# A change to a kernel

A Trainium2 kernel in Tile. Each change is traced through the code before it is run; then its result is given, and at the end why.

## The inputs

From the reference program:

~~~python
D_MODEL = 2048
BATCH = 1
SEQ = 256
DEPTH = 1
SSM_EXPAND = 2
SSM_D_INNER = SSM_EXPAND * D_MODEL
SSM_HEAD_DIM = 64
SSM_HEADS = SSM_D_INNER // SSM_HEAD_DIM
SSM_GROUPS = 8
SSM_STATE = 128
SSM_CONV = 4
SSM_CHUNK = 256
SSM_CONV_DIM = SSM_D_INNER + 2 * SSM_GROUPS * SSM_STATE
ATTN_HEADS = 16
ATTN_HEAD_DIM = 128
ATTN_D = ATTN_HEADS * ATTN_HEAD_DIM
MOBA_BLOCK = 256
MOBA_TOPK = 3
Q_CHUNK = 16
N_BRANCH = 2
COL_SIZES = (SSM_D_INNER, SSM_CONV_DIM, SSM_HEADS, ATTN_D, ATTN_D, ATTN_D, ATTN_D, N_BRANCH * D_MODEL)
IN_COLS = sum(COL_SIZES)
EPS = 1e-6
NEG = -1e30
kernel_name = "hybrid_ssd_moba_gated_block"
_drawn_inputs = setup_inputs
def setup_inputs(seed: int = 0) -> dict:
    key = jax.random.key(seed)
    ks = jax.random.split(key, 16)
    f32 = jnp.float32
    x = jax.random.normal(ks[0], (BATCH, SEQ, D_MODEL), f32)
    norm_w = 1.0 + 0.02 * jax.random.normal(ks[1], (DEPTH, D_MODEL), f32)
    w_in = jax.random.normal(ks[2], (DEPTH, D_MODEL, IN_COLS), f32) * D_MODEL ** -0.5
    conv_w = jax.random.normal(ks[3], (DEPTH, SSM_CONV, SSM_CONV_DIM), f32) * SSM_CONV ** -0.5
    conv_b = 0.02 * jax.random.normal(ks[4], (DEPTH, SSM_CONV_DIM), f32)
    dt0 = jnp.exp(jax.random.uniform(ks[5], (DEPTH, SSM_HEADS), f32, math.log(1e-3), math.log(1e-1)))
    dt_bias = dt0 + jnp.log(-jnp.expm1(-dt0))
    A_log = jnp.log(jax.random.uniform(ks[6], (DEPTH, SSM_HEADS), f32, 1.0, 16.0))
    D_skip = 1.0 + 0.1 * jax.random.normal(ks[7], (DEPTH, SSM_HEADS), f32)
    ssm_norm_w = 1.0 + 0.02 * jax.random.normal(ks[8], (DEPTH, SSM_D_INNER), f32)
    w_ssm_proj = jax.random.normal(ks[9], (DEPTH, SSM_D_INNER, D_MODEL), f32) * SSM_D_INNER ** -0.5
    w_attn_proj = jax.random.normal(ks[10], (DEPTH, ATTN_D, D_MODEL), f32) * ATTN_D ** -0.5
    gate_bias = 0.02 * jax.random.normal(ks[11], (DEPTH, N_BRANCH * D_MODEL), f32)
    w_out = jax.random.normal(ks[12], (DEPTH, D_MODEL, D_MODEL), f32) * D_MODEL ** -0.5
    final_norm_w = 1.0 + 0.02 * jax.random.normal(ks[13], (D_MODEL,), f32)
    return {"x": x, "norm_w": norm_w, "w_in": w_in, "conv_w": conv_w, "conv_b": conv_b,
            "dt_bias": dt_bias, "A_log": A_log, "D_skip": D_skip, "ssm_norm_w": ssm_norm_w,
            "w_ssm_proj": w_ssm_proj, "w_attn_proj": w_attn_proj, "gate_bias": gate_bias,
            "w_out": w_out, "final_norm_w": final_norm_w}
def setup_inputs(seed=0):
    import zlib
    import numpy as np
    out = dict(_drawn_inputs(seed))
    spreads = {}
    factors = {'norm_w': 3.597,
     'conv_b': 15.048,
     'ssm_norm_w': 84.922,
     'gate_bias': 8.0,
     'final_norm_w': 21.41,
     'D_skip': 64.0}
    for name, (base, spread) in spreads.items():
        noise = np.random.default_rng([zlib.crc32(name.encode()), seed]).standard_normal(out[name].shape)
        drawn = base * np.exp(spread * noise) if base else spread * noise
        out[name] = __import__('jax').numpy.asarray(drawn.astype(out[name].dtype))
    for name, factor in factors.items():
        out[name] = (out[name] * factor).astype(out[name].dtype)
    return out
~~~

## The kernel

This version passes the check below. Lines that stand in the diff are not repeated here, as marked.

~~~python
from contextlib import ExitStack
import numpy as np
import concourse.bass as bass
import concourse.tile as tile
from concourse import mybir
from concourse._compat import with_exitstack
from concourse.masks import make_identity
F32 = mybir.dt.float32
F32R = mybir.dt.float32r
AF = mybir.ActivationFunctionType
OP = mybir.AluOpType
P = 128
S = 256
D = 2048
KT = D // P
DI = 4096
NG = 8
HEADS = 64
HPG = HEADS // NG
# ... lines 20 to 28 stand in the diff
C_B = C_X + 4096
C_C = C_B + 1024
C_DT = 10240
C_Q = C_DT + HEADS
C_K = C_Q + 2048
C_V = C_K + 2048
C_GA = C_V + 2048
C_GS = C_GA + 2048
C_GT = C_GS + 2048
def stream():
    out = []
    def proj(name, i, *pieces):
# ... lines 41 to 57 stand in the diff
        for j in (jj, jj + 1):
            proj("gs", j, (C_GS + j * 512, 512))
        for j in (jj, jj + 1):
            sp(NG // 2 - 1, j)
    for u in range(4):
        for n, c in (("q", C_Q), ("k", C_K), ("v", C_V), ("ga", C_GA)):
            proj(n, u, (c + u * 512, 512))
    for jj in (0, 2):
        for j in (jj, jj + 1):
            proj("gt", j, (C_GT + j * 512, 512))
        for j in (jj, jj + 1):
            out.append(("ap", j, "w_attn_proj", [(j * 512, 512)], 0, D))
    for j in range(4):
        out.append(("wo", j, "w_out", [(j * 512, 512)], 0, D))
    return out
def chunks():
    out = []
    for b, (_, _, _, pieces, _, rows) in enumerate(stream()):
        cols = sum(n for _, n in pieces)
        per = CH // cols
        out += [(b, k, per, cols) for k in range(0, rows // P, per)]
    return out
def pack(mats):
    parts = []
    for _, _, m, pieces, row, rows in stream():
        w = mats[m]
        block = [w[row : row + rows, c : c + n] for c, n in pieces]
        block = block[0] if len(block) == 1 else np.concatenate(block, axis=1)
        cols = block.shape[1]
        per = CH // cols
        block = block.reshape(rows // (P * per), per, P, cols).transpose(0, 2, 1, 3)
        parts.append(block.reshape(-1, P, CH))
    return np.concatenate(parts, axis=0)
@with_exitstack
def hybrid_block(
    ctx: ExitStack,
    tc: tile.TileContext,
    wpk: bass.AP,
# ... lines 96 to 101 stand in the diff
):
    nc = tc.nc
    ctx.enter_context(tc.manual_schedule())
    cpool = ctx.enter_context(tc.tile_pool(name="cpool", bufs=1))
    wpool = ctx.enter_context(tc.tile_pool(name="wpool", bufs=LA + 1))
    hpool = ctx.enter_context(tc.tile_pool(name="hpool", bufs=1))
    apool = ctx.enter_context(tc.tile_pool(name="apool", bufs=4))
    pool = ctx.enter_context(tc.tile_pool(name="pool", bufs=1))
    dpool = ctx.enter_context(tc.tile_pool(name="dpool", bufs=1, space=bass.MemoryType.DRAM))
    ps_acc = ctx.enter_context(tc.tile_pool(name="ps_acc", bufs=2, space=bass.MemoryType.PSUM))
    ps_sm = ctx.enter_context(tc.tile_pool(name="ps_sm", bufs=4, space=bass.MemoryType.PSUM))
    def big(name, tag, dtype=F32):
        return pool.tile([P, 4, S], dtype, tag=tag, name=name, bufs=BUFS[tag])
    def small(name):
        return ps_sm.tile([P, 512], F32, tag="sm", name=name)
    blocks = stream()
    cks = chunks()
# ... lines 119 to 125 stand in the diff
        o += n
        return colt[:, o - n : o]
    nw = colsl(16)
    cw = colsl(192).rearrange("p (t k) -> p t k", k=4)
    cb = colsl(48)
# ... lines 131 to 142 stand in the diff
        nc.gpsimd.affine_select(
            out=mask[:, c0 : c0 + P], in_=mask[:, c0 : c0 + P], pattern=[[1, P]],
            compare_op=OP.is_ge, fill=0.0, base=0, channel_multiplier=-1,
        )
    amask = cpool.tile([P, 384], F32, name="amask")
    nc.gpsimd.memset(amask, 0.0)
    for c0 in (0, 256):
        nc.gpsimd.affine_select(
            out=amask[:, c0 : c0 + P], in_=amask[:, c0 : c0 + P], pattern=[[-1, P]],
            compare_op=OP.is_ge, fill=NEG, base=0, channel_multiplier=1,
# ... lines 153 to 159 stand in the diff
    def load(n):
# ... lines 161 to 201 stand in the diff
                cs = slice(c * P, (c + 1) * P)
                for i in range(per):
                    k = k0 + i
                    ah, al = operand(name, row // P + k)
                    mm(dst, wh[:, i, cs], ah, k == 0 and c % 2 == 0, False)
                    mm(dst, wh[:, i, cs], al, False, False)
                    mm(dst, wl[:, i, cs], ah, False, k == last_k)
    for i in range(4):
        xt.append(big("xt", "xs" if i < 2 else "cumb"))
# ... lines 211 to 233 stand in the diff
                nc.vector.scalar_tensor_tensor(
# ... lines 235 to 270 stand in the diff
        some = False
        for t in list(queue[:heads]):
            some = True
            try:
                next(t)
            except StopIteration:
# ... lines 277 to 286 stand in the diff
            nc.gpsimd.affine_select(
# ... lines 288 to 333 stand in the diff
        for d in (1, 2, 3):
            nc.vector.scalar_tensor_tensor(
                dst[:, d:], u[:, : S - d], cw[:, ct, 3 - d : 4 - d], dst[:, d:], op0=OP.mult, op1=OP.add
            )
    def bc_task(g, acc):
        bc = pool.tile([P, 2, S], F32, tag="bc", name="bc")
        for i in range(2):
            tap(bc[:, i], acc[:, i * S : (i + 1) * S], 32 + 8 * i + g)
        for i in range(2):
# ... lines 343 to 348 stand in the diff
        nc.tensor.matmul(pcb[:, S:384], bc[:, 0, P:], bc[:, 1, P:], start=False, stop=True, skip_group_check=True)
        yield
        cbm = pool.tile([P, 384], F32, tag="s", name="cbm", bufs=2)
        nc.vector.tensor_mul(cbm, pcb[:, :384], mask)
        wk["cbm", g] = cbm
    def x_task(g, acc):
        xs = big("xs", "xs")
        for i in range(4):
            tap(xs[:, i], acc[:, i * S : (i + 1) * S], 4 * g + i)
        for i in range(4):
            conv(xs[:, i], acc[:, i * S : (i + 1) * S], 4 * g + i)
            if i < 3:
                yield
        ssd.append(ssd_task(g, xs))
    def ssd_task(g, xs):
        nc.scalar.activation(xs, xs, AF.Silu)
        cB = []
        for i in range(2):
            t = big("cumb", "cumb")
# ... lines 368 to 373 stand in the diff
        def xtr(t):
            px[t] = small("px")
            for i in range(4):
                nc.tensor.transpose(px[t][:, i * P : (i + 1) * P], xs[:, i, t * P : (t + 1) * P], ident)
        def xmul(t):
            nc.vector.tensor_tensor(
                xd[:, t].rearrange("p (h c) -> p h c", h=HPG),
                px.pop(t).rearrange("p (h c) -> p h c", h=HPG),
                dt_tok[:, t, g * HPG : (g + 1) * HPG].rearrange("p (h o) -> p h o", o=1).broadcast_to([P, HPG, 64]),
                op=OP.mult,
            )
        y = big("y", "y")
        cbm = wk.pop(("cbm", g))
        es = {}
        yps = {}
        def decay(p):
            e = es[p] = pool.tile([P, 2, 384], F32, tag="e", name="e", bufs=3)
            for j in range(2):
                h = 2 * p + j
                hh = g * HPG + h
                cbr = cB[h // 4][:, h % 4]
                for st, sl, dst in ((0, slice(0, S), slice(0, S)), (1, slice(P, S), slice(S, 384))):
                    nc.vector.tensor_scalar(
                        e[:, j, dst], cbr[:, sl], pc_tok[:, st, hh : hh + 1], 0.0, op0=OP.subtract, op1=OP.max
                    )
            nc.scalar.activation(e, e, AF.Exp, scale=-1.0)
        def emul(p):
            e = es[p]
            nc.vector.tensor_mul(e, e, cbm.rearrange("p (o l) -> p o l", o=1).broadcast_to([P, 2, 384]))
        def ymm(p):
            e = es.pop(p)
            if p % 2 == 0:
                yps[p // 2] = small("yp")
            yp = yps[p // 2][:, (p % 2) * S : (p % 2 + 1) * S]
            for st in range(2):
                for j in range(2):
                    h = 2 * p + j
                    r = slice(j * 64, (j + 1) * 64)
                    nc.tensor.matmul(
                        yp[r, st * P :], xd[:, st, h * 64 : (h + 1) * 64],
                        e[:, j, :S] if st == 0 else e[:, j, S:384],
                        start=(st == 0 and p % 2 == 0), stop=(st == 1), skip_group_check=True,
                    )
        def yev(q):
            yp = yps.pop(q)
            for i in (2 * q, 2 * q + 1):
                nc.vector.scalar_tensor_tensor(
                    y[:, i], xs[:, i], dsk[:, 4 * g + i : 4 * g + i + 1], yp[:, (i % 2) * S : (i % 2 + 1) * S],
                    op0=OP.mult, op1=OP.add,
                )
        xtr(0)
        decay(0)
        yield
        xmul(0)
        xtr(1)
        emul(0)
        yield
        xmul(1)
        decay(1)
        yield
        ymm(0)
        emul(1)
        decay(2)
        yield
        ymm(1)
        emul(2)
        decay(3)
        yield
        yev(0)
        ymm(2)
        emul(3)
        yield
        ymm(3)
        yield
        yev(1)
        yield
        while ("z", g) not in wk:
            yield
        sz = wk.pop(("z", g))
# ... lines 453 to 472 stand in the diff
        yield
        nc.vector.tensor_sub(lo, y, hi.bitcast(F32))
        y_hi[g], y_lo[g] = hi, lo
    SC = 128.0 ** -0.5
    def head_task(u, h, q, k, v, og):
        if h == 1:
            for _ in range(3):
                yield
        ps = small("ps")
        nc.tensor.matmul(ps[:, :P], q[:, h, :P], k[:, h, :P], start=True, stop=True, skip_group_check=True)
        nc.tensor.matmul(ps[:, P:384], q[:, h, P:], k[:, h, :], start=False, stop=True, skip_group_check=True)
        yield
        s = pool.tile([P, 384], F32, tag="s", name="s", bufs=2)
        m = pool.tile([P, 8], F32, name="m", bufs=2)
        nc.vector.tensor_add(s, ps[:, :384], amask)
        nc.vector.reduce_max(m[:, 0:1], s[:, :P], axis=mybir.AxisListType.X)
        nc.vector.reduce_max(m[:, 1:2], s[:, P:], axis=mybir.AxisListType.X)
        nc.vector.tensor_scalar(m[:, 2:4], m[:, 0:2], -SC, None, op0=OP.mult)
        nc.scalar.activation(s[:, :P], s[:, :P], AF.Exp, bias=m[:, 2:3], scale=SC, accum_out=m[:, 4:5])
        nc.scalar.activation(s[:, P:], s[:, P:], AF.Exp, bias=m[:, 3:4], scale=SC, accum_out=m[:, 5:6])
        yield
        yield
        nc.vector.reciprocal(m[:, 6:8], m[:, 4:6])
        nc.vector.tensor_scalar(s[:, :P], s[:, :P], m[:, 6:7], None, op0=OP.mult)
        nc.vector.tensor_scalar(s[:, P:], s[:, P:], m[:, 7:8], None, op0=OP.mult)
        yield
        pp = small("pp")
        for i in range(3):
            nc.tensor.transpose(pp[:, i * P : (i + 1) * P], s[:, i * P : (i + 1) * P], ident)
        yield
        p = pool.tile([P, 384], F32, tag="e", name="p", bufs=3)
        nc.scalar.copy(p, pp[:, :384])
        yield
        po = small("po")
        hs = slice(h * P, (h + 1) * P)
        nc.tensor.matmul(po[:, :S], v[:, 0, hs], p[:, : 2 * P], start=True, stop=False, skip_group_check=True)
        nc.tensor.matmul(po[:, P:S], v[:, 1, hs], p[:, 2 * P :], start=False, stop=True, skip_group_check=True)
        yield
        while ("ga", u) not in wk:
            yield
        nc.vector.tensor_mul(og[:, h], po[:, :S], wk["ga", u][:, h])
        if h == 3:
            yield
            hi = apool.tile([P, 4, S], F32R, tag="ahi", name="ahi")
            lo = apool.tile([P, 4, S], F32R, tag="alo", name="alo")
            nc.scalar.copy(hi, og)
            yield
            nc.vector.tensor_sub(lo, og, hi.bitcast(F32))
            o_hi[u], o_lo[u] = hi, lo
    def flat(t):
# ... lines 523 to 529 stand in the diff
            )
            nc.scalar.activation(t, t, AF.Silu)
# ... lines 532 to 538 stand in the diff
        for c in range(4):
            nc.scalar.activation(sig[:, c], acc[:, c * S : (c + 1) * S], AF.Sigmoid, bias=gb[:, j0 + c : j0 + c + 1])
        wk[name, j] = sig
        yield
    def sp_task(i, acc):
        part, j = i
        if "mix" not in wk:
            wk["mix"] = mpool.tile([P, KT, S], F32, tag="mix", name="mix")
        m = flat(wk["mix"][:, 4 * j : 4 * j + 4])
        if part == 0:
            nc.scalar.copy(m, acc)
        else:
            nc.vector.tensor_add(m, acc, m)
        if part == DI // QR - 1:
            yield
            nc.vector.tensor_mul(m, m, flat(wk.pop(("gs", j))))
        yield
    def qkv_task(name, u, acc):
        t = big(name, {"q": "xs", "k": "cumb", "v": "z", "ga": "xd"}[name])
        if name == "ga":
            nc.scalar.activation(flat(t), acc, AF.Silu)
        else:
            nc.scalar.copy(flat(t), acc)
        wk[name, u] = t
        if name == "v":
            v = flat(t).rearrange("p (a b) -> p a b", a=2)
            og = big("og", "y")
            attn.extend(head_task(u, h, wk["q", u], wk["k", u], v, og) for h in range(4))
        yield
    def ap_task(j, acc):
        m = flat(wk["mix"][:, 4 * j : 4 * j + 4])
        sig = flat(wk.pop(("gt", j)))
        nc.vector.tensor_mul(sig, acc, sig)
        nc.vector.tensor_add(m, m, sig)
        m_hi[j] = big("m_hi", ("xs", "xs", "z", "z")[j], F32R)
        m_lo[j] = big("m_lo", ("cumb", "cumb", "xd", "y")[j], F32R)
        nc.scalar.copy(flat(m_hi[j]), m)
        yield
        nc.vector.tensor_sub(flat(m_lo[j]), m, flat(m_hi[j]).bitcast(F32))
        if j == 3:
            xr = mpool.tile([P, 2, D], F32, tag="mix", name="xr")
            nc.gpsimd.dma_start(xr, x.rearrange("(t p) d -> p t d", p=P))
# ... lines 581 to 599 stand in the diff
        elif name == "z":
            t = z_task(i, acc)
        elif name in ("gs", "gt"):
            t = gate_task(name, i, acc)
        elif name == "sp":
            t = sp_task(i, acc)
        elif name == "ap":
            t = ap_task(i, acc)
        elif name == "wo":
            t = wo_task(i, acc)
        else:
            t = qkv_task(name, i, acc)
        evac.append(t)
# ... lines 613 to 622 stand in the diff
        name, i, _, _, _, rows = blocks[b]
# ... lines 624 to 655 stand in the diff
    nc.vector.tensor_scalar(a, ss, 1.0 / n, EPS, op0=OP.mult, op1=OP.add)
    nc.scalar.activation(r, a, AF.Sqrt)
    return a, r
def rstd_newton(nc, out, a, r):
    nc.vector.reciprocal(out, r)
    nc.vector.tensor_mul(r, out, out)
    nc.vector.scalar_tensor_tensor(r, r, -0.5, a, op0=OP.mult, op1=OP.mult)
    nc.vector.scalar_tensor_tensor(out, r, 1.5, out, op0=OP.add, op1=OP.mult)
def kernel(**inputs):
    import concourse.bacc as bacc
    from concourse.bass_utils import run_bass_kernel_spmd
    f = {k: np.asarray(v) for k, v in inputs.items()}
    def per_tile(v):
        return np.ascontiguousarray(v.reshape(-1, P).T)
    wpk = pack({m: f[m][0] for m in ("w_in", "w_ssm_proj", "w_attn_proj", "w_out")})
    x = np.ascontiguousarray(f["x"][0])
    xT = np.ascontiguousarray(x.reshape(S, KT, P).transpose(2, 1, 0))
    cw = np.ascontiguousarray(f["conv_w"][0].reshape(4, 48, P).transpose(2, 1, 0)).reshape(P, 192)
    cols = np.concatenate(
        [
            per_tile(f["norm_w"][0]), cw, per_tile(f["conv_b"][0]),
            per_tile(np.repeat(f["D_skip"][0], 64)), per_tile(f["ssm_norm_w"][0]), per_tile(f["gate_bias"][0]),
# ... lines 678 to 687 stand in the diff
        nc.dram_tensor(n, a.shape, mybir.dt.from_np(a.dtype), kind="ExternalInput").ap() for n, a in arrays.items()
    ]
    args.append(nc.dram_tensor("out", (S, D), F32, kind="ExternalOutput").ap())
    with tile.TileContext(nc) as tc:
        hybrid_block(tc, *args)
    r = run_bass_kernel_spmd(nc, [arrays], core_ids=[0])
    return r.results[0]["out"].reshape(1, S, D)
~~~

## The check

Each version is built for the chip and then run in the instruction-level simulator with its race detector on. The run must end, and the outputs must be finite and agree with the reference within bounds. A version can fail by a data race, a semaphore race, a deadlock, NaN or inf, wrong values, a read of memory that it has not written, or a refusal by the build. The simulator fills memory that was never written with NaN and refuses most reads of bytes that still belong to an earlier tile. Tile gives a tile its slot at its first write; tiles of one tag take their slots in the order in which the code first writes them, while other ready work may be reordered; a deadlock over slots is found when the kernel is built.

## Change 1, to the kernel above

~~~diff
--- before.py
+++ after.py
@@ -20,9 +20,10 @@
 AH = 16
 EPS = 1e-6
 PF, LA = 8, 3
-BUFS = {"xs": 2, "cumb": 2, "z": 2, "xd": 1, "y": 1, "sig": 2}
+BUFS = {"xs": 2, "cumb": 2, "z": 3, "xd": 1, "y": 1, "sig": 2}
 NEG = -1e30
 CH = 1024
+WARM = 12
 QR = 1024
 C_Z = 0
 C_X = 4096
@@ -41,17 +42,17 @@
         out.append((name, i, "w_in", list(pieces), 0, D))
     def sp(part, j):
         out.append(("sp", (part, j), "w_ssm_proj", [(j * 512, 512)], part * QR, QR))
-    proj("z", 0, (C_Z, 512))
-    proj("dt", 0, (C_DT, P))
+    for g in (0, 1):
+        proj("z", g, (C_Z + g * 512, 512))
     for g in range(NG):
         proj("bc", g, (C_B + g * P, P), (C_C + g * P, P))
         proj("x", g, (C_X + g * 512, 512))
+        if 1 < g + 1 < NG:
+            proj("z", g + 1, (C_Z + (g + 1) * 512, 512))
         part, half = divmod(g - 3, 2)
         if part >= 0:
             sp(part, 2 * half)
             sp(part, 2 * half + 1)
-        if g + 1 < NG:
-            proj("z", g + 1, (C_Z + (g + 1) * 512, 512))
     for j in (2, 3):
         sp((NG - 3) // 2, j)
     for jj in (0, 2):
@@ -96,6 +97,7 @@
     xT: bass.AP,
     x: bass.AP,
     cols: bass.AP,
+    wdt: bass.AP,
     head: bass.AP,
     fw: bass.AP,
     out: bass.AP,
@@ -119,7 +121,7 @@
     NCK = len(cks)
     NCOL = 16 + 48 * 4 + 48 + 32 + 32 + 32
     colt = cpool.tile([P, NCOL], F32, name="colt")
-    nc.gpsimd.dma_start(colt, cols)
+    nc.scalar.dma_start(colt, cols)
     o = 0
     def colsl(n):
         nonlocal o
@@ -131,12 +133,17 @@
     dsk = colsl(32)
     snw = colsl(32)
     gb = colsl(32)
-    hd = cpool.tile([HEADS, 2], F32, name="hd")
-    nc.gpsimd.dma_start(hd, head)
+    hd = cpool.tile([P, 2, HEADS], F32, name="hd")
+    nc.gpsimd.dma_start(hd, bass.AP(tensor=head.tensor, offset=head.offset, ap=[[0, P], [1, 2 * HEADS]]))
     ident = cpool.tile([P, P], F32, name="ident")
     make_identity(nc, ident)
     ones = cpool.tile([P, P], F32, name="ones")
-    nc.gpsimd.memset(ones, 1.0)
+    nc.vector.memset(ones, 1.0)
+    warm = cpool.tile([P, 1], F32, name="warm")
+    nc.scalar.activation(warm, ones[:, 0:1], AF.Sqrt)
+    pw = small("pw")
+    for _ in range(WARM):
+        nc.tensor.matmul(pw[:, :P], ones, ones, start=True, stop=True)
     mask = cpool.tile([P, 384], F32, name="mask")
     nc.gpsimd.memset(mask, 1.0)
     for c0 in (0, 256):
@@ -153,7 +160,7 @@
         )
     dt_tok = cpool.tile([P, 2, HEADS], F32, name="dt_tok")
     pc_tok = cpool.tile([P, 2, HEADS], F32, name="pc_tok")
-    ssq = cpool.tile([P, 2, 4], F32, name="ssq")
+    ssq = cpool.tile([P, 2, 5], F32, name="ssq")
     h_hi = hpool.tile([P, KT, S], F32R, name="h_hi")
     h_lo = hpool.tile([P, KT, S], F32R, name="h_lo")
     raws, his, los = {}, {}, {}
@@ -161,41 +168,48 @@
         if n < NCK:
             raws[n] = wpool.tile([P, CH], F32, tag="raw", name="raw", bufs=6)
             nc.sync.dma_start(raws[n], wpk[n])
+    def part(n, which, bufs):
+        if NCK - 8 <= n < NCK - 4:
+            return apool.tile([P, CH], F32R, tag="a" + which, name="a" + which)
+        return wpool.tile([P, CH], F32R, tag="w" + which, name="w" + which, bufs=bufs)
     def split_hi(n):
         if n < NCK:
-            his[n] = wpool.tile([P, CH], F32R, tag="whi", name="whi", bufs=LA + 2)
+            his[n] = part(n, "hi", LA + 2)
             nc.scalar.copy(his[n], raws[n])
     def split_lo(n):
         if n < NCK:
-            los[n] = wpool.tile([P, CH], F32R, tag="wlo", name="wlo", bufs=LA + 1)
+            los[n] = part(n, "lo", LA + 1)
             nc.vector.tensor_sub(los[n], raws.pop(n), his[n].bitcast(F32))
     xt, hp_hi, hp_lo = [], [], []
     y_hi, y_lo = {}, {}
     o_hi, o_lo = {}, {}
     m_hi, m_lo = {}, {}
     def operand(name, k, sl=slice(0, S)):
-        for names, hi, lo in ((("z0", "dt"), hp_hi, hp_lo), (("sp",), y_hi, y_lo), (("ap",), o_hi, o_lo), (("wo",), m_hi, m_lo)):
-            if name in names:
+        for of, hi, lo in (("first", hp_hi, hp_lo), ("sp", y_hi, y_lo), ("ap", o_hi, o_lo), ("wo", m_hi, m_lo)):
+            if name == of:
                 return hi[k // 4][:, k % 4, sl], lo[k // 4][:, k % 4, sl]
         return h_hi[:, k, sl], h_lo[:, k, sl]
-    def matmuls(n, acc):
+    def matmuls(n, acc, spans=((0, 0, 512), (1, 0, 512)), keep=False):
         b, k0, per, ncol = cks[n]
         name, i, _, _, row, rows = blocks[b]
-        name = "z0" if (name, i) == ("z", 0) else name
+        name = "first" if b < 2 else name
         last_k = rows // P - 1
-        wh = his.pop(n).rearrange("p (k c) -> p k c", k=per)
-        wl = los.pop(n).rearrange("p (k c) -> p k c", k=per)
+        wh = his[n].rearrange("p (k c) -> p k c", k=per)
+        wl = los[n].rearrange("p (k c) -> p k c", k=per)
+        if not keep:
+            del his[n], los[n]
         def mm(dst, a, bb, start, stop):
             nc.tensor.matmul(dst, a, bb, start=start, stop=stop, skip_group_check=True)
         if name in ("v", "wo"):
-            for t in range(2):
-                dst = acc[:, t * 512 : (t + 1) * 512]
+            for t, c0, c1 in spans:
+                at = 0 if keep else t * 512
+                dst = acc[:, at : at + c1 - c0]
                 for i in range(per):
                     k = k0 + i
                     ah, al = operand(name, row // P + k, slice(t * P, (t + 1) * P))
-                    mm(dst, ah, wh[:, i], k == 0, False)
-                    mm(dst, ah, wl[:, i], False, False)
-                    mm(dst, al, wh[:, i], False, k == last_k)
+                    mm(dst, ah, wh[:, i, c0:c1], k == 0, False)
+                    mm(dst, ah, wl[:, i, c0:c1], False, False)
+                    mm(dst, al, wh[:, i, c0:c1], False, k == last_k)
         else:
             for c in range(ncol // P):
                 dst = acc[:, c * S : (c + 1) * S]
@@ -211,23 +225,30 @@
         hp_hi.append(apool.tile([P, 4, S], F32R, tag="ahi", name="hp_hi"))
         hp_lo.append(apool.tile([P, 4, S], F32R, tag="alo", name="hp_lo"))
     mpool = ctx.enter_context(tc.tile_pool(name="mpool", bufs=1))
-    xtok = mpool.tile([P, 2, D], F32, tag="mix", name="xtok")
     for n in range(8):
         ks = slice(n % 2 * 2, n % 2 * 2 + 2)
         nc.sync.dma_start(xt[n // 2][:, ks], xT[:, 2 * n : 2 * n + 2])
         if n < 6:
             load(n)
-        if n == 3:
-            for t in range(2):
-                nc.sync.dma_start(xtok[:, t], x[t * P : (t + 1) * P])
+    wd = big("wd", "xd").rearrange("p a b -> p (a b)").rearrange("p (k c) -> p k c", c=HEADS)
+    nc.gpsimd.dma_start(wd, wdt)
     for n in range(6, PF):
         load(n)
+    sq = {}
     def first_hi(n):
         if n < 8:
             for k in (2 * n, 2 * n + 1):
                 nc.scalar.activation(
                     hp_hi[k // 4][:, k % 4], xt[k // 4][:, k % 4], AF.Identity, scale=nw[:, k : k + 1]
                 )
+    total = pool.tile([P, 2, S], F32, tag="y", name="total", bufs=1)
+    def first_sq(n):
+        if n < 8:
+            sq[n] = pool.tile([P, 2, S], F32, tag="sig", name="sq", bufs=BUFS["sig"]) if n else total
+            nc.scalar.activation(sq[n], xt[n // 2][:, n % 2 * 2 : n % 2 * 2 + 2], AF.Square)
+    def first_sum(n):
+        if 0 < n < 8:
+            nc.vector.tensor_add(total, total, sq.pop(n))
     def first_lo(n):
         if n < 8:
             for k in (2 * n, 2 * n + 1):
@@ -235,36 +256,58 @@
                     hp_lo[k // 4][:, k % 4], xt[k // 4][:, k % 4], nw[:, k : k + 1],
                     hp_hi[k // 4][:, k % 4].bitcast(F32), op0=OP.mult, op1=OP.subtract,
                 )
+    pss = small("pss")
+    def token_sums(dst, src):
+        for t in range(2):
+            nc.tensor.matmul(
+                dst[:, t : t + 1], src[:, t * P : (t + 1) * P], ones[:, 0:1], start=(t == 0), stop=True,
+                skip_group_check=True,
+            )
+    def bcast(dst, col):
+        dg = pool.tile([P, 2, P], F32, name="dg")
+        for t in range(2):
+            nc.vector.tensor_scalar(dg[:, t], ident, col[:, t : t + 1], None, op0=OP.mult)
+        yield
+        for t in range(2):
+            nc.tensor.matmul(dst[:, t * P : (t + 1) * P], ones, dg[:, t], start=(t == 0), stop=True, skip_group_check=True)
     rsb = cpool.tile([P, S], F32, name="rsb")
     def init_task():
-        for _ in range(4):
+        for _ in range(5):
             yield
-        st = pool.tile([P, 8], F32, name="st")
-        for t in range(2):
-            nc.scalar.activation(xtok[:, t], xtok[:, t], AF.Square, accum_out=st[:, t : t + 1])
+        nc.vector.tensor_add(total[:, 0], total[:, 0], total[:, 1])
+        yield
+        yield
+        token_sums(pss, total[:, 0])
+        yield
+        a, r = rstd_root(nc, pool, pss[:, 0:2], D)
+        col = pool.tile([P, 2], F32, name="col", bufs=2)
+        rstd_newton(nc, col, a, r)
+        pr = small("pr")
+        yield from bcast(pr, col)
+        yield
+        nc.vector.tensor_copy(rsb, pr[:, :S])
+        wk["rsb"] = rsb
+        yield
+        pd = small("pd")
+        for i in range(4):
+            for k in range(4):
+                kk = 4 * i + k
+                nc.vector.scalar_tensor_tensor(
+                    xt[i][:, k], xt[i][:, k], nw[:, kk : kk + 1], rsb, op0=OP.mult, op1=OP.mult
+                )
+            ks = slice(4 * i, 4 * i + 4)
+            nc.scalar.copy(h_hi[:, ks], xt[i])
             yield
-        a, r = rstd_root(nc, pool, st[:, 0:2], D)
-        rstd_newton(nc, st[:, 2:4], a, r)
-        dg = pool.tile([P, 2, P], F32, name="dg", tag="bc")
-        for t in range(2):
-            nc.vector.tensor_scalar(dg[:, t], ident, st[:, 2 + t : 3 + t], None, op0=OP.mult)
-        pr = small("pr")
-        for t in range(2):
-            nc.tensor.matmul(pr[:, t * P : (t + 1) * P], ones, dg[:, t], start=(t == 0), stop=True, skip_group_check=True)
-        yield
-        nc.vector.tensor_copy(rsb, pr[:, :S])
-        for i in range(5):
-            if i < 4:
-                for k in range(4):
-                    kk = 4 * i + k
-                    nc.vector.scalar_tensor_tensor(
-                        xt[i][:, k], xt[i][:, k], nw[:, kk : kk + 1], rsb, op0=OP.mult, op1=OP.mult
+            nc.vector.tensor_sub(h_lo[:, ks], xt[i], h_hi[:, ks].bitcast(F32))
+            for k in range(4):
+                for t in range(2):
+                    nc.tensor.matmul(
+                        pd[:, t * HEADS : (t + 1) * HEADS], xt[i][:, k, t * P : (t + 1) * P], wd[:, 4 * i + k],
+                        start=(i + k + t == 0), stop=(i == 3 and k == 3), skip_group_check=True,
                     )
-                nc.scalar.copy(h_hi[:, 4 * i : 4 * i + 4], xt[i])
-            if i > 0:
-                ks = slice(4 * i - 4, 4 * i)
-                nc.vector.tensor_sub(h_lo[:, ks], xt[i - 1], h_hi[:, ks].bitcast(F32))
-            yield
+            if i < 2:
+                yield
+        ssd.append(dt_task(pd))
     wk = {}
     evac, ssd, attn = [], [], []
     def step(queue, heads=None):
@@ -277,10 +320,10 @@
                 queue.remove(t)
         return some
     scratch = dpool.tile([HEADS, S], F32, name="scratch")
-    def dt_task(acc):
-        tt = pool.tile([HEADS, 4, S], F32, tag="y", name="tt", bufs=1)
+    def dt_task(pd):
+        tt = pool.tile([P, 4, 2, HEADS], F32, tag="y", name="tt", bufs=1)
         t0, t1, t2, t3 = (tt[:, i] for i in range(4))
-        av = pool.tile([HEADS, 1], F32, name="av")
+        bias, av = (hd[:, i : i + 1].broadcast_to([P, 2, HEADS]) for i in range(2))
         ut = pool.tile([P, 2, S], F32, tag="xd", name="ut", bufs=1)
         nc.gpsimd.memset(ut, 1.0)
         for t in range(2):
@@ -288,46 +331,41 @@
                 out=ut[:, t], in_=ut[:, t], pattern=[[1, S]], compare_op=OP.is_ge,
                 fill=0.0, base=-t * P, channel_multiplier=-1,
             )
-        nc.scalar.activation(av, hd[:, 1:2], AF.Exp)
-        nc.vector.tensor_mul(t0, acc[:HEADS, :S], rsb[:HEADS])
-        nc.vector.tensor_scalar(t0, t0, hd[:, 0:1], None, op0=OP.add)
+        nc.scalar.activation(hd[:, 1], hd[:, 1], AF.Exp)
+        nc.vector.tensor_add(t0, pd[:, : 2 * HEADS].rearrange("p (a b) -> p a b", a=2), bias)
         nc.vector.scalar_tensor_tensor(t1, t0, -1.0, t0, op0=OP.mult, op1=OP.max)
         nc.scalar.activation(t1, t1, AF.Exp, scale=-1.0)
         yield
         nc.vector.tensor_scalar(t2, t1, 2.0, None, op0=OP.add)
         nc.vector.reciprocal(t2, t2)
         nc.vector.tensor_mul(t1, t1, t2)
-        yield
         nc.vector.tensor_mul(t2, t1, t1)
+        yield
         nc.vector.tensor_scalar(t3, t2, 1.0 / 19, 1.0 / 17, op0=OP.mult, op1=OP.add)
         for d in (15, 13, 11, 9, 7, 5, 3, 1):
             nc.vector.tensor_mul(t3, t3, t2)
             nc.vector.tensor_scalar(t3, t3, 1.0 / d, None, op0=OP.add)
-            if d in (13, 9, 5):
+            if d in (11, 5):
                 yield
         nc.vector.scalar_tensor_tensor(t3, t3, 2.0, t1, op0=OP.mult, op1=OP.mult)
-        yield
-        nc.vector.scalar_tensor_tensor(t1, t0, 0.0, t3, op0=OP.max, op1=OP.add)
-        nc.vector.tensor_scalar(t2, t1, av, None, op0=OP.mult)
+        nc.vector.scalar_tensor_tensor(dt_tok, t0, 0.0, t3, op0=OP.max, op1=OP.add)
+        nc.vector.tensor_mul(t2, dt_tok, av)
+        yield
+        yield
+        pc = small("pc")
+        for t in range(2):
+            nc.tensor.matmul(pc[:HEADS, :S], t2[:, t], ut[:, t], start=(t == 0), stop=(t == 1))
+        yield
+        cum = pool.tile([HEADS, S], F32, tag="bc", name="cum")
+        nc.vector.tensor_copy(cum, pc[:HEADS, :S])
+        nc.gpsimd.dma_start(scratch, cum)
         yield
         pt = small("pt")
         for t in range(2):
-            nc.tensor.transpose(pt[:, t * HEADS : (t + 1) * HEADS], t1[:, t * P : (t + 1) * P], ident[:HEADS, :HEADS])
-            nc.tensor.transpose(pt[:, (2 + t) * HEADS : (3 + t) * HEADS], t2[:, t * P : (t + 1) * P], ident[:HEADS, :HEADS])
-        da = pool.tile([P, 2, HEADS], F32, name="da")
-        nc.vector.tensor_copy(dt_tok.rearrange("p a b -> p (a b)"), pt[:, : 2 * HEADS])
-        nc.vector.tensor_copy(da.rearrange("p a b -> p (a b)"), pt[:, 2 * HEADS : 4 * HEADS])
-        yield
-        pc = small("pc")
-        for t in range(2):
-            nc.tensor.matmul(pc[:HEADS, :S], da[:, t], ut[:, t], start=(t == 0), stop=(t == 1))
-        nc.vector.tensor_copy(t3, pc[:HEADS, :S])
-        nc.gpsimd.dma_start(scratch, t3)
-        yield
-        pt = small("pt")
-        for t in range(2):
-            nc.tensor.transpose(pt[:, t * HEADS : (t + 1) * HEADS], t3[:, t * P : (t + 1) * P], ident[:HEADS, :HEADS])
+            nc.tensor.transpose(pt[:, t * HEADS : (t + 1) * HEADS], cum[:, t * P : (t + 1) * P], ident[:HEADS, :HEADS])
+        yield
         nc.vector.tensor_copy(pc_tok.rearrange("p a b -> p (a b)"), pt[:, : 2 * HEADS])
+        yield
     def tap(dst, u, ct):
         nc.scalar.activation(dst, u, AF.Identity, bias=cb[:, ct : ct + 1], scale=cw[:, ct, 3:4])
     def conv(dst, u, ct):
@@ -343,6 +381,7 @@
             conv(bc[:, i], acc[:, i * S : (i + 1) * S], 32 + 8 * i + g)
             yield
         nc.scalar.activation(bc, bc, AF.Silu)
+        yield
         yield
         pcb = small("pcb")
         nc.tensor.matmul(pcb[:, :S], bc[:, 0, :P], bc[:, 1, :], start=True, stop=True)
@@ -368,6 +407,7 @@
             h0 = g * HPG + 4 * i
             nc.gpsimd.dma_start(t, bass.AP(tensor=scratch.tensor, offset=scratch.offset + h0 * S, ap=[[0, P], [1, 4 * S]]))
             cB.append(t)
+        yield
         yield
         xd = pool.tile([P, 2, 512], F32, tag="xd", name="xd", bufs=1)
         px = {}
@@ -453,20 +493,24 @@
         nc.vector.tensor_mul(y, y, sz)
         nc.scalar.activation(sz, y, AF.Square)
         yield
+        yield
         nc.vector.tensor_add(sz[:, 0:2], sz[:, 0:2], sz[:, 2:4])
         nc.vector.tensor_add(sz[:, 0], sz[:, 0], sz[:, 1])
         yield
+        yield
         pn = small("pn")
-        nc.tensor.matmul(pn[:, :S], ones, sz[:, 0], start=True, stop=True)
-        yield
-        rs = pool.tile([P, S], F32, name="rsg")
-        a, r = rstd_root(nc, pool, pn[:, :S], DI // NG)
-        yield
-        rstd_newton(nc, rs, a, r)
+        token_sums(pn, sz[:, 0])
+        yield
+        a, r = rstd_root(nc, pool, pn[:, 0:2], DI // NG)
+        yield
+        col = pool.tile([P, 2], F32, name="col", bufs=2)
+        rstd_newton(nc, col, a, r)
+        rs = small("rs")
+        yield from bcast(rs, col)
         yield
         for i in range(4):
             ct = 4 * g + i
-            nc.vector.scalar_tensor_tensor(y[:, i], y[:, i], snw[:, ct : ct + 1], rs, op0=OP.mult, op1=OP.mult)
+            nc.vector.scalar_tensor_tensor(y[:, i], y[:, i], snw[:, ct : ct + 1], rs[:, :S], op0=OP.mult, op1=OP.mult)
         hi = apool.tile([P, 4, S], F32R, tag="ahi", name="ahi")
         lo = apool.tile([P, 4, S], F32R, tag="alo", name="alo")
         nc.scalar.copy(hi, y)
@@ -523,7 +567,9 @@
         return t.rearrange("p a b -> p (a b)")
     def z_task(g, acc):
         t = big("z", "z")
-        if g == 0:
+        if g < 2:
+            while "rsb" not in wk:
+                yield
             nc.vector.tensor_tensor(
                 t, acc.rearrange("p (a b) -> p a b", a=4),
                 rsb.rearrange("p (o b) -> p o b", o=1).broadcast_to([P, 4, S]), op=OP.mult,
@@ -532,7 +578,6 @@
         else:
             nc.scalar.activation(flat(t), acc, AF.Silu)
         wk["z", g] = t
-        yield
     def gate_task(name, j, acc):
         sig = big("sig", "sig")
         j0 = 4 * j + (0 if name == "gs" else 16)
@@ -581,19 +626,38 @@
             fwt = hpool.tile([P, D], F32, tag="h_lo", name="fwt")
             nc.gpsimd.dma_start(fwt, bass.AP(tensor=fw.tensor, offset=fw.offset, ap=[[0, P], [1, D]]))
             wk["xr"], wk["fwt"] = xr, fwt
+    def residual(acc, j, t, c0, c1, slot):
+        js = slice(j * 512 + c0, j * 512 + c1)
+        r = wk["xr"][:, t, js]
+        nc.vector.tensor_add(r, acc, r)
+        sq = pool.tile([P, 512], F32, tag="e", name="sq", bufs=3)
+        nc.scalar.activation(sq[:, : c1 - c0], r, AF.Square, accum_out=ssq[:, t, slot : slot + 1])
+        nc.vector.tensor_mul(r, r, wk["fwt"][:, js])
     def wo_task(j, acc):
         for t in range(2):
-            js = slice(j * 512, (j + 1) * 512)
-            r = wk["xr"][:, t, js]
-            nc.vector.tensor_add(r, acc[:, t * 512 : (t + 1) * 512], r)
-            sq = pool.tile([P, 512], F32, tag="e", name="sq", bufs=3)
-            nc.scalar.activation(sq, r, AF.Square, accum_out=ssq[:, t, j : j + 1])
-            nc.vector.tensor_mul(r, r, wk["fwt"][:, js])
-        yield
+            residual(acc[:, t * 512 : (t + 1) * 512], j, t, 0, 512, j)
+        yield
+    def final_norm(t, slots):
+        fin = pool.tile([P, 2], F32, name="fin", bufs=2)
+        nc.vector.reduce_sum(fin[:, 0:1], ssq[:, t, :slots], axis=mybir.AxisListType.X)
+        a, r = rstd_root(nc, pool, fin[:, 0:1], D)
+        yield
+        rstd_newton(nc, fin[:, 1:2], a, r)
+        xr = wk["xr"]
+        for i in (0, 3, 1, 2):
+            js = slice(i * 512, (i + 1) * 512)
+            if i < 3:
+                nc.vector.tensor_scalar(xr[:, t, js], xr[:, t, js], fin[:, 1:2], None, op0=OP.mult)
+                nc.sync.dma_start(out[t * P : (t + 1) * P, js], xr[:, t, js])
+            else:
+                nc.scalar.activation(xr[:, t, js], xr[:, t, js], AF.Copy, scale=fin[:, 1:2])
+                nc.scalar.dma_start(out[t * P : (t + 1) * P, js], xr[:, t, js])
+    def last_task(acc):
+        residual(acc[:, :512], 3, 0, 0, 512, 3)
+        yield
+        yield from final_norm(0, 4)
     def evacuate(name, i, acc):
-        if name == "dt":
-            t = dt_task(acc)
-        elif name == "bc":
+        if name == "bc":
             t = bc_task(i, acc)
         elif name == "x":
             t = x_task(i, acc)
@@ -613,10 +677,13 @@
     for n in range(LA + 1):
         first_hi(n)
         split_hi(n)
+        first_sq(n)
         if n < LA:
             first_lo(n)
             split_lo(n)
+            first_sum(n)
     evac.append(init_task())
+    last_x = max(n for n in range(NCK) if blocks[cks[n][0]][:2] == ("x", NG - 2))
     acc = None
     for n in range(NCK):
         b, k0, per, _ = cks[n]
@@ -624,32 +691,33 @@
         load(n + PF)
         first_hi(n + LA + 1)
         split_hi(n + LA + 1)
+        first_sq(n + LA + 1)
         first_lo(n + LA)
         split_lo(n + LA)
+        first_sum(n + LA)
         busy = step(evac)
         if k0 == 0:
             acc = ps_acc.tile([P, 1024], F32, tag="acc", name="acc")
-        matmuls(n, acc)
-        if not busy or b < 15 or len(ssd) > 1:
+        if n < NCK - 8:
+            matmuls(n, acc)
+        else:
+            matmuls(n, acc, ((0, 0, 512),), keep=True)
+        if not busy or b < 15 or len(ssd) > 1 or n > last_x:
             step(ssd, 1)
         step(attn, 2)
         if name == "ap" and (k0, i) == (0, 0):
             assert not attn
-        if k0 + per == rows // P:
+        if k0 + per == rows // P and n < NCK - 1:
             evacuate(name, i, acc)
-    while step(evac):
+    evac.append(last_task(acc))
+    for c in (0, 256):
+        acc = small("half")
+        for n in range(NCK - 8, NCK):
+            step(evac)
+            matmuls(n, acc, ((1, c, c + 256),), keep=True)
+        residual(acc[:, :256], 3, 1, c, c + 256, 3 + c // 256)
+    for _ in final_norm(1, 5):
         pass
-    fin = pool.tile([P, 8], F32, name="fin")
-    nc.vector.reduce_sum(fin[:, 0:2], ssq, axis=mybir.AxisListType.X)
-    a, r = rstd_root(nc, pool, fin[:, 0:2], D)
-    rstd_newton(nc, fin[:, 2:4], a, r)
-    xr = wk["xr"]
-    for h in range(2):
-        hs = slice(h * 1024, (h + 1) * 1024)
-        nc.vector.tensor_scalar(xr[:, 0, hs], xr[:, 0, hs], fin[:, 2:3], None, op0=OP.mult)
-        nc.sync.dma_start(out[:P, hs], xr[:, 0, hs])
-        nc.scalar.activation(xr[:, 1, hs], xr[:, 1, hs], AF.Copy, scale=fin[:, 3:4])
-        nc.sync.dma_start(out[P:, hs], xr[:, 1, hs])
 def rstd_root(nc, pool, ss, n):
     a = pool.tile(list(ss.shape), F32, tag="rs_a", name="rs_a")
     r = pool.tile(list(ss.shape), F32, tag="rs_r", name="rs_r")
@@ -678,10 +746,11 @@
         ],
         axis=1,
     )
-    head = np.stack([f["dt_bias"][0], f["A_log"][0]], axis=1)
+    head = np.stack([f["dt_bias"][0], f["A_log"][0]])
+    wdt = f["w_in"][0][:, C_DT : C_DT + HEADS].reshape(KT, P, HEADS).transpose(1, 0, 2)
     arrays = {
         "wpk": wpk, "xT": xT, "x": x, "cols": np.ascontiguousarray(cols),
-        "head": np.ascontiguousarray(head), "fw": np.ascontiguousarray(f["final_norm_w"].reshape(1, D)),
+        "wdt": np.ascontiguousarray(wdt), "head": np.ascontiguousarray(head), "fw": np.ascontiguousarray(f["final_norm_w"].reshape(1, D)),
     }
     nc = bacc.Bacc("TRN2", target_bir_lowering=False, num_devices=1)
     args = [
~~~

### Trace

1. The diff, hunk by hunk.
- Constants: `"z": 3`, `WARM = 12`.
- `stream()`: z0 and z1 first, `dt` gone, z(g+1) placed straight after x(g).
- Signature: `wdt` added.
- Setup: `colt` on the scalar queue, `hd` [P,2,64] by broadcast DMA, `ones` on Vector, `warm`, and `pw` (tag "sm") with 12 matmuls. `ssq` is [P,2,5].
- `part()` puts splits NCK-8..NCK-5 in apool tags "ahi"/"alo". `matmuls` gets `spans` and `keep`, and "first" covers b<2.
- `xtok` goes. `wd` (tag "xd"), `total` (tag "y") and `sq` (tag "sig") arrive.
- `token_sums`, `bcast`, a new `init_task`, and `dt_task(pd)` in the `ssd` queue, with `cum` on tag "bc".
- Extra yields in `bc_task` and `ssd_task`; the group norm uses [P,2] statistics and `rs` in PSUM.
- `z_task` waits for `rsb`. The last block is split into t=0 and two halves of t=1, followed by `final_norm`.
- Host: `head` stacked (2,64), `wdt` [128,16,64].

2. SBUF space, in bytes per partition with 32 B padding.
- cpool: 1408+512+512+512+32+1536+1536+512+512+64+1024 = 8160.
- wpool: (6+5+4)*4096 = 61440. hpool 32768, apool 32768, mix 16384. Running total 151520.
- pool: xs 8192, cumb 8192, z 12288, xd 4096, y 4096, sig 8192, dg 1024, bc 2048, s 3072, e 9216, col 64, m 64, fin 64, rs_a 32, rs_r 32 = 60672.
- The sum is 212192. The Trainium skill's SBUF page gives about 208 KiB usable, or about 212,800 bytes. The printed tiles fit with about 600 bytes over. Shrinking `rs_a`/`rs_r` and dropping `rsg` pay for part of the third z slot.

3. Startup. Can `sq` jam its two slots? sq3 is written before the loop. At n=0 `first_sq(4)` takes the second slot, then `first_sum(3)` frees sq3, and n=1 writes sq5. `first_sum(7)` runs at n=4. `init_task` spends n=0..4 on its five yields and folds `total` at n=5, so it folds a full sum.

4. `init_task` continues: token sums at n=7, root, newton and `dg` at n=8, `pr` matmuls at n=9, `rsb` at n=10. z0 ends at n=7 and its task waits from n=8. Could PE block on a third `acc` before `pr` is issued? z0 holds one acc and z1 (n=8..15) the other. The third acc is bc0's at n=16. `z_task(0)` runs at n=10 just after `wk["rsb"] = rsb`, and `z_task(1)` at n=16 before bc0's first matmul. No cycle.

5. Are h_hi/h_lo ready for bc0? i=0 is written at n=11/12, i=1 at 13/14, i=2 at 15/16, i=3 at 16/17. bc0 has 4 chunks of four k, reading k 0-3 at n=16 through k 12-15 at n=19, each after `step(evac)`. z1 reads hp through "first". All are written first.

6. PSUM bits. `token_sums` starts only at t=0. The PSUM page says first_mm clears the whole bank's bits, so column 1 meets a clear bit and overwrites. `bcast` is the same at columns 128-255. `pd` has `start=(i + k + t == 0)`: the t=1 columns meet clear bits at i=k=0 and accumulate afterwards. pw, pss, pr and pd take the four sm slots; `pc` at n=23 reuses pw's, which has no reader and whose matmuls are issued at the head.

7. `dt_task`. It is appended at n=17 and first stepped there. `wd` was last read in the same trip by `step(evac)`, ahead of `ut`'s memset on tag "xd". `tt` follows `total`, whose last read was at n=7. Shapes: `t0` [P,2,64], `pd` viewed [P,2,64], `bias` and `av` broadcast from [P,1,64]. `hd[:, 1]` is exponentiated before `av` is read. `t2[:, t]` [P,64] against `ut[:, t]` gives [64,256]. The values are tokens by heads, so `dt_tok` needs no transpose. `head` is (2,64), row 0 bias and row 1 A_log, matching `hd`.

8. Tag "bc" has one slot: does `cum` meet a live `bc`? bc_task(0) runs at n=20 (taps, conv 0), 21 (conv 1), 22 (Silu), 23 (added yield), 24 (pcb matmuls). `dt_task` runs 17, 18, 19, 20, 21, 22, 23 (`pc`), 24 (`cum`), 25 (`pt`), 26 (`pc_tok`). At n=24 `step(evac)` issues pcb's reads before `step(ssd, 1)` writes `cum`. The next `bc` is at n=32, after `cum`'s transposes at 25. It closes by the order of two calls within one trip.

9. `ssd_task` now takes 20 steps: xd at S3, the last xs read at S10, z popped at S11, the last sz read at S15, y_hi set at S20. Will every `sp` find its y_hi?
- ssd0 runs n=31..50, ssd1 51..70, ssd2 71..90. sp(0,0) is at n=88 and needs y0 and y1: ready.
- ssd3 starts at 91, reaches S5 at 95, then steps only when evac is idle or a second task is queued: S6/S7 at 98/99, S8/S9 at 106/107, S10 at 111, S20 at 121. ssd4 is sparse from 122 and ends at 152. sp(1,0) at 144 needs y2 and y3: ready.
- ssd5 starts at 154. `last_x` is 163, so every trip steps from 164, and it ends at 179. sp(2,0) at 192 needs y4 and y5: ready.
- ssd6 is 180..199 and ssd7 200..219. sp(3,0) at 224 needs y6 and y7: ready by five trips.

10. Slots on that timetable. z3 is written at 68 with z0 free at 45; z6 at 144 with z3 free at 116; z7 at 172 with z4 free at 147. xs5 at 136 against xs3's release at 111. cbm5 at 133 against cbm3's at 106. ahi for y4 at 151 against y0's last read at 121. x0's acc is last read at 31 and reused at 32. None is reversed.

11. Group norm. `sz[:, 0]` holds the sum over four tiles; token sums add the 128 partitions, 512 channels in all, matching `DI // NG`. `ones.T @ dg` puts each token's factor in every row. The Vector operation then has a single PSUM tensor input, `rs[:, :S]`, which the PSUM page permits.

12. The tail. `part` takes apool for NCK-8..NCK-5, first written at trip NCK-12; the o_hi tiles were last read by the ap blocks, which end 32 chunks before NCK. The last four use wlo's four slots, first taken at trip NCK-7 and waiting on chunks used by NCK-9. With `keep=True` all eight pairs stay live: 4 in apool, 4 in wpool. `last_task(acc)` binds the t=0 accumulator before `acc` is rebound. Each half starts at k=0 in its own sm tile and writes `acc[:, 0:256]`.

13. Are all statistics written before they are summed? t=0 uses slots 0..3. t=1 uses 0..2 from `wo_task`, then 3 and 4 from the halves. `final_norm(0, 4)` roots and newtons on the second and third tail trips, so the single rs_a slot is free before `final_norm(1, 5)`. Output columns 0, 3, 1, 2 are all sent for both t.

14. Weighing. Nothing reached a fault. The nearest things are the space margin of about 600 bytes, `cum` against `bc`, and y7's five-trip margin before sp(3,0) starts. The riskiest new access is `cum` on the single "bc" slot; it closes on `step(evac)` standing before `step(ssd, 1)` in trip 24. The forecast is a pass.

Verdict before the run: it passes the check (chance of passing: 88 in 100).

### Result

The version passed the check.

## Why change 1 passed

A near version deadlocked:

~~~text
DeadlockException: Deadlock detected!
Tile sq_191 (needed by I-192, InstActivation from kernel.py::240) is waiting for a slot of tag 'sig' of pool 'pool' (bufs=2); all of that tag's slots are held by sq_171, sq_181.
Tile ut_893 (needed by I-894, InstMemset from kernel.py::319) is waiting for a slot of tag 'xd' of pool 'pool' (bufs=1); all of that tag's slots are held by wd_158.
Tile raw_245 (needed by I-246, InstDMACopy from kernel.py::170) is waiting for a slot of tag 'raw' (without tag= or offset=, a tile's tag is its name) of pool 'wpool' (bufs=6); all of that tag's slots are held by raw_148, raw_151, raw_154, raw_160, raw_162, raw_203.
[cut]
~~~

From that version to this one (the hunks that bear on the fault; 7 others are left out):

~~~diff
--- before.py
+++ after.py
@@ -235,8 +242,12 @@
                     hp_hi[k // 4][:, k % 4], xt[k // 4][:, k % 4], AF.Identity, scale=nw[:, k : k + 1]
                 )
+    total = pool.tile([P, 2, S], F32, tag="y", name="total", bufs=1)
     def first_sq(n):
         if n < 8:
-            sq[n] = pool.tile([P, 2, S], F32, tag="sig", name="sq", bufs=BUFS["sig"])
+            sq[n] = pool.tile([P, 2, S], F32, tag="sig", name="sq", bufs=BUFS["sig"]) if n else total
             nc.scalar.activation(sq[n], xt[n // 2][:, n % 2 * 2 : n % 2 * 2 + 2], AF.Square)
+    def first_sum(n):
+        if 0 < n < 8:
+            nc.vector.tensor_add(total, total, sq.pop(n))
     def first_lo(n):
         if n < 8:
@@ -262,15 +273,12 @@
     rsb = cpool.tile([P, S], F32, name="rsb")
     def init_task():
-        total = pool.tile([P, 2, S], F32, tag="y", name="total")
-        for n in range(1, 8):
-            nc.vector.tensor_add(total, sq.pop(0) if n == 1 else total, sq.pop(n))
-            if n > 3:
-                yield
+        for _ in range(5):
+            yield
         nc.vector.tensor_add(total[:, 0], total[:, 0], total[:, 1])
         yield
+        yield
         token_sums(pss, total[:, 0])
         yield
         a, r = rstd_root(nc, pool, pss[:, 0:2], D)
-        yield
         col = pool.tile([P, 2], F32, name="col", bufs=2)
         rstd_newton(nc, col, a, r)
@@ -651,6 +682,7 @@
             first_lo(n)
             split_lo(n)
+            first_sum(n)
     evac.append(init_task())
-    last_x = max(n for n in range(NCK) if blocks[cks[n][0]][0] == "x")
+    last_x = max(n for n in range(NCK) if blocks[cks[n][0]][:2] == ("x", NG - 2))
     acc = None
     for n in range(NCK):
@@ -663,8 +695,12 @@
         first_lo(n + LA)
         split_lo(n + LA)
+        first_sum(n + LA)
         busy = step(evac)
         if k0 == 0:
             acc = ps_acc.tile([P, 1024], F32, tag="acc", name="acc")
-        matmuls(n, acc)
+        if n < NCK - 8:
+            matmuls(n, acc)
+        else:
+            matmuls(n, acc, ((0, 0, 512),), keep=True)
         if not busy or b < 15 or len(ssd) > 1 or n > last_x:
             step(ssd, 1)
~~~

The version passed. The easiest place to break was tag `"sig"`: two slots, but seven `sq` tiles (sq1 to sq7) to pass through.

The rule comes from the code and the message. A slot is freed only after the last use (read or write) of its tile, and `manual_schedule()` with in-order engines means a reader must not sit behind work that waits on the blocked write.

In the near version all eight squares took `"sig"`, and their only readers were the adds in `init_task`, first stepped in trip 0. Four squares are written before that. `sq_171` and `sq_181` held both slots, so the third, `sq_191`, stopped Scalar. Behind it stood `first_hi(3)`. On Vector, `first_lo(3)` in trip 0 needs that result and precedes the adds that would free a slot. That closes the cycle. The `ut`/`wd` and `raw` lines of the message are likely its consequences, since their releases lie further down the same stalled streams.

Here square 0 goes into `total`. `first_sum(1)` is issued straight after `split_lo(1)`, so sq1 is free for sq3. `first_sum(2)` frees sq2 for sq4, and `first_sum(n + LA)` in each trip keeps at most two live. `init_task` folds `total` only at n=5, after `first_sum(7)` at n=4.

On a chip. No chip run of this version is shown, and a pass in the simulator leaves that open.

The trace in hindsight. The forecast was right. Step 3 decided it: it asked whether `sq` could jam two slots and closed the question on `first_sum`. It starts from "sq3 is written before the loop" and leaves out the earlier hand-over, where `first_sum(1)` frees sq1 for sq3. That is the first reuse of a `"sig"` slot here; the near version stopped at its own first reuse, one square earlier, at square 2. The recount gives the same space total (212192 bytes, about 600 under the limit), the same `dt_task` trips 17 to 26, and y7 ready at 219 against the start of sp(3,0) at 224. The pass settles the doubts about space, `cum` on tag "bc" and y7's margin for this build and simulator.

To carry over. When temporaries rotate through fewer slots than are written in a prologue, find the reader that frees each slot and check that it is issued before any work on its engine that depends on what follows the blocked write.
